# A change to a kernel

A Trainium2 kernel in raw Bass for eight cores. Each change is traced through the code before it is run; then its result is given, and at the end why.

## The inputs

From the reference program:

~~~python
D_MODEL = 1024
BATCH = 1
SEQ = 512
DEPTH = 2
CHUNK = 64
N_MIXERS = 2
N_A_LAYERS = (DEPTH + 1) // 2
N_B_LAYERS = DEPTH // 2
EPS = 1e-6
NEG_INF = -1e30
GMLP_CHUNK = 128
GMLP_FFN = 6 * D_MODEL
GMLP_HALF = GMLP_FFN // 2
GMLP_GROUPS = 8
GMLP_GROUP_WIDTH = GMLP_HALF // GMLP_GROUPS
HEAD_DIM = 64
N_Q_HEADS = D_MODEL // HEAD_DIM
N_KV_HEADS = 4
Q_PER_KV = N_Q_HEADS // N_KV_HEADS
Q_WIDTH = N_Q_HEADS * HEAD_DIM
KV_WIDTH = N_KV_HEADS * HEAD_DIM
WINDOW = 128
WINDOW_CHUNKS = WINDOW // CHUNK
ROPE_THETA = 10000.0
PEER_HEADS = 8
PEER_KEYS = 128
PEER_EXPERTS = PEER_KEYS * PEER_KEYS
PEER_QUERY_DIM = 256
PEER_HALF = PEER_QUERY_DIM // 2
PEER_TOPK = 16
PEER_TOKEN_BLOCK = 128
kernel_name = "hybrid_gmlp_swa_sink_peer_stream"
_drawn_inputs = setup_inputs
def setup_inputs(seed: int = 0) -> dict:
    key = jax.random.key(seed)
    ks = jax.random.split(key, 24)
    f32 = jnp.float32
    nrm = lambda k, shape, scale: jax.random.normal(k, shape, f32) * scale
    return {
        "x": nrm(ks[0], (BATCH, SEQ, D_MODEL), 1.0),
        "mix_norm_g": 1.0 + nrm(ks[1], (DEPTH, D_MODEL), 0.01),
        "ffn_norm_g": 1.0 + nrm(ks[2], (DEPTH, D_MODEL), 0.01),
        "gmlp_w_in": nrm(ks[3], (N_A_LAYERS, D_MODEL, GMLP_FFN), D_MODEL ** -0.5),
        "gmlp_b_in": nrm(ks[4], (N_A_LAYERS, GMLP_FFN), 0.01),
        "gmlp_ln_g": 1.0 + nrm(ks[5], (N_A_LAYERS, GMLP_HALF), 0.01),
        "gmlp_ln_b": nrm(ks[6], (N_A_LAYERS, GMLP_HALF), 0.01),
        "gmlp_w_s": nrm(ks[7], (N_A_LAYERS, GMLP_GROUPS, GMLP_CHUNK, GMLP_CHUNK), 0.5 * GMLP_CHUNK ** -0.5),
        "gmlp_b_s": 1.0 + nrm(ks[8], (N_A_LAYERS, GMLP_GROUPS, GMLP_CHUNK), 0.1),
        "gmlp_w_out": nrm(ks[9], (N_A_LAYERS, GMLP_HALF, D_MODEL), GMLP_HALF ** -0.5),
        "gmlp_b_out": nrm(ks[10], (N_A_LAYERS, D_MODEL), 0.01),
        "attn_w_qkv": nrm(ks[11], (N_B_LAYERS, D_MODEL, Q_WIDTH + 2 * KV_WIDTH), D_MODEL ** -0.5),
        "attn_b_qkv": nrm(ks[12], (N_B_LAYERS, Q_WIDTH + 2 * KV_WIDTH), 0.01),
        "attn_q_gain": 1.0 + nrm(ks[13], (N_B_LAYERS, HEAD_DIM), 0.01),
        "attn_k_gain": 1.0 + nrm(ks[14], (N_B_LAYERS, HEAD_DIM), 0.01),
        "attn_sinks": nrm(ks[15], (N_B_LAYERS, N_Q_HEADS), 0.5),
        "attn_w_o": nrm(ks[16], (N_B_LAYERS, Q_WIDTH, D_MODEL), Q_WIDTH ** -0.5),
        "attn_b_o": nrm(ks[17], (N_B_LAYERS, D_MODEL), 0.01),
        "peer_w_query": nrm(ks[18], (DEPTH, D_MODEL, PEER_HEADS * PEER_QUERY_DIM), D_MODEL ** -0.5),
        "peer_keys_1": nrm(ks[19], (DEPTH, PEER_KEYS, PEER_HALF), PEER_HALF ** -0.5),
        "peer_keys_2": nrm(ks[20], (DEPTH, PEER_KEYS, PEER_HALF), PEER_HALF ** -0.5),
        "peer_expert_u": nrm(ks[21], (DEPTH, PEER_EXPERTS, D_MODEL), D_MODEL ** -0.5),
        "peer_expert_v": nrm(ks[22], (DEPTH, PEER_EXPERTS, D_MODEL), PEER_HEADS ** -0.5),
    }
def setup_inputs(seed=0):
    import zlib
    import numpy as np
    out = dict(_drawn_inputs(seed))
    spreads = {}
    factors = {'gmlp_ln_g': 4.025,
     'gmlp_ln_b': 4.073,
     'attn_b_qkv': 3.53,
     'attn_q_gain': 8.0,
     'attn_k_gain': 8.0,
     'attn_sinks': 8.0,
     'attn_b_o': 3.815}
    for name, (base, spread) in spreads.items():
        noise = np.random.default_rng([zlib.crc32(name.encode()), seed]).standard_normal(out[name].shape)
        drawn = base * np.exp(spread * noise) if base else spread * noise
        out[name] = __import__('jax').numpy.asarray(drawn.astype(out[name].dtype))
    for name, factor in factors.items():
        out[name] = (out[name] * factor).astype(out[name].dtype)
    return out
~~~

## The kernel

This version passes the check below. Parts that the changes do not touch are left out, as marked.

~~~python
from contextlib import ExitStack
import concourse.bass as bass
import numpy as np
from concourse import mybir
ALU = mybir.AluOpType
ACT = mybir.ActivationFunctionType
F32 = mybir.dt.float32
BF16 = mybir.dt.bfloat16
U32 = mybir.dt.uint32
AX_X = mybir.AxisListType.X
P = 128
CORES = 8
SEQ = 512
D = 1024
KT = D // P
OWN = SEQ // CORES
HALF = 3072
GROUPS = 8
FT = HALF // P
FT_GROUP = FT // GROUPS
HD = 64
SLOTS = 8
QK_HEADS = SLOTS + 4
PH = 8
TOPK = 16
NKEYS = 128
EXPERTS = NKEYS * NKEYS
EPS = 1e-6
NEG = -1e30
LOWEST = -3.0e38
CH = 4096
NV = NU = NOUT = HALF // 512
C_V, C_U, C_OUT = 0, NV, NV + NU
NSPLIT = NV + NU + NOUT
ROWSUM_AFTER = 4
D_Q0, D_KV, D_Q, D_WO, D_Q1 = 0, 4, 5, 7, 9
NDIRECT = 13
CHUNKS = NSPLIT + NDIRECT
RAW = 4
WSP = 3
U_RING, V_RING, DIAGS = 8, 6, 8
ARENA = 18504
ROUNDS = [PH, PH // 2]
PIECE = TOPK // 2
WEIGHED = TOPK // 4
AHEAD = 2
COL_GAIN, COL_UB, COL_LNG, COL_LNB, NCOLS = 0, 32, 56, 80, 104
def build(nc, x_main, x_prev, stream, columns, rows, v_bias, mix_main, mix_prev, b_s, peer_gain, keys,
          u_table0, v_table0, u_table1, v_table1, qkv_bias, qk_gain, rope, key_mask, sinks, out):
    u_tables, v_tables = [u_table0, u_table1], [v_table0, v_table1]
    with ExitStack() as ctx:
        def sb(name, shape, dt=F32):
            return ctx.enter_context(nc.sbuf_tensor(name, shape, dt))
        sems = {}
        def sem(name):
            if name not in sems:
                sems[name] = ctx.enter_context(nc.semaphore(name))
            return sems[name]
        xres = sb("xres", [P, D])
        raw = [sb(f"raw{b}", [P, CH]) for b in range(RAW)]
        wsp = [sb(f"wsp{b}", [P, CH]) for b in range(WSP)]
        cols = sb("cols", [P, NCOLS])
        bias_row = sb("bias_row", [1, D])
        gain_b = sb("gain_b", [P, D])
        spread_row = gain_b[0:1, :]
        ident = sb("ident", [P, P])
        twin = sb("twin", [P, P])
        ones = sb("ones", [P, P])
        iota16 = sb("iota16", [P, TOPK])
        epsilon = sb("epsilon", [P, 1])
        keysT = sb("keysT", [P, 2, 2, NKEYS])
        small = sb("small", [P, 64])
        junk = sb("junk", [P, D])
        arena = sb("arena", [P, ARENA])
        acc = ctx.enter_context(nc.psum_tensor("acc", [P, D], F32))
        mid = ctx.enter_context(nc.psum_tensor("mid", [P, D], F32))
        pb = {i: ctx.enter_context(nc.psum_tensor(f"bank{i}", [P, 512], F32)) for i in range(4, 8)}
        accs = [acc[:, 0:512], acc[:, 512:1024]]
        mids = [mid[:, 0:512], mid[:, 512:1024]]
        class Area:
            def __init__(self):
                self.at = 0
            def take(self, words, dt=F32):
                a = arena[:, self.at:self.at + words]
                self.at += words
                assert self.at <= ARENA, self.at
                return a if dt == F32 else a.bitcast(dt)
        a = Area()
        vm = a.take(HALF)
        ve = a.take(NV * 256).rearrange("p (c n) -> p c n", c=NV)
        u_T = a.take(HALF).rearrange("p (f t) -> p f t", f=FT)
        vbias = a.take(HALF)
        mix_add = vbias.rearrange("p (f t) -> p f t", f=FT)
        wm = a.take(1024).rearrange("p (g i) -> p g i", g=GROUPS)
        wp = a.take(1024).rearrange("p (g i) -> p g i", g=GROUPS)
        rowsum = a.take(1024).rearrange("p (g i) -> p g i", g=GROUPS)
        bs_b = a.take(1024).rearrange("p (g i) -> p g i", g=GROUPS)
        hT = [a.take(512, BF16).rearrange("p (k t) -> p k t", k=KT) for _ in range(2)]
        heT = [a.take(256, BF16).rearrange("p (k t) -> p k t", k=KT) for _ in range(2)]
        yf = [a.take(512) for _ in range(2)]
        y_T = [[a.take(256, BF16).rearrange("p (f t) -> p f t", f=4) for _ in range(2)] for _ in range(2)]
        bn_m = a.take(36).rearrange("p (c s) -> p c s", c=NV)
        bn_e = a.take(36).rearrange("p (c s) -> p c s", c=NV)
        xe = vm[0:OWN, 0:D]
        xn, xen = u_T.rearrange("p f t -> p (f t)")[:, 0:D], u_T.rearrange("p f t -> p (f t)")[0:OWN, D:2 * D]
        hTf = u_T.rearrange("p f t -> p (f t)")[:, 2 * D:3 * D].rearrange("p (k t) -> p k t", k=KT)
        heTf = vm[:, D:D + 512].rearrange("p (k t) -> p k t", k=KT)
        a = Area()
        u_rows = [a.take(D) for _ in range(U_RING)]
        v_rows = [a.take(D) for _ in range(V_RING)]
        diag = [a.take(P) for _ in range(DIAGS)]
        xT = a.take(D)
        q_T = a.take(2 * 256).rearrange("p (b n) -> p b n", b=2)
        q_rows = [a.take(256) for _ in range(2)]
        expert = a.take(P, U32).rearrange("p (r k) -> p r k", r=PH)
        dots = a.take(P).rearrange("p (r k) -> p r k", r=PH)
        gates = a.take(P).rearrange("p (r k) -> p r k", r=PH)
        best = a.take(P).rearrange("p (r k) -> p r k", r=PH)
        spare = junk[:, 0:256].rearrange("p (s n) -> p s n", s=2)
        cand = junk[:, 256:512]
        spare_c = junk[:, 512:768]
        routing = sb("routing", [P, 232])
        topv = routing[:, 0:32].rearrange("p (s k) -> p s k", s=2)
        topi = routing[:, 32:64].bitcast(U32).rearrange("p (s k) -> p s k", s=2)
        topf = routing[:, 64:96].rearrange("p (s k) -> p s k", s=2)
        bestp = routing[:, 96:112].bitcast(U32)
        place = routing[:, 112:128].bitcast(U32).rearrange("p (s k) -> p s k", s=2)
        placef = routing[:, 144:160]
        chosen = routing[:, 176:192].rearrange("p (s k) -> p s k", s=2)
        hot = junk[:, 768:1024].rearrange("p (k j) -> p k j", j=TOPK)
        nbest = routing[:, 208:216]
        gsum = routing[:, 216:224]
        grec = routing[:, 224:232]
        a = Area()
        bqkv = a.take(1024)
        rope_c = a.take(QK_HEADS * HD).rearrange("p (h d) -> p h d", d=HD)
        rope_s = a.take(QK_HEADS * HD).rearrange("p (h d) -> p h d", d=HD)
        mask = a.take(512)
        sink = a.take(SLOTS)
        qkg = a.take(2 * HD).rearrange("p (s d) -> p s d", s=2)
        rope_t = a.take(2 * HD).rearrange("p (s d) -> p s d", s=4)
        assert a.at <= U_RING * D
        qkv = a.take(1024)
        turned = a.take(QK_HEADS * HD)
        t_c = a.take(QK_HEADS * HD)
        t_s = a.take(QK_HEADS * HD)
        squares = a.take(QK_HEADS * HD)
        qk_T = a.take(768).rearrange("p (b t) -> p b t", b=6)
        prob = a.take(1024).rearrange("p (r b k) -> p r b k", r=2, b=4)
        prob_T = a.take(1024).rearrange("p (r b t) -> p r b t", r=2, b=4)
        attn_T = a.take(512).rearrange("p (z b t) -> p z b t", z=2, b=4)
        x1c = a.take(512)
        head_ss, head_rt, head_rs = a.take(12), a.take(12), a.take(12)
        smax, nmax, ssum, esink, srec = (a.take(8) for _ in range(5))
        assert a.at <= (U_RING + V_RING) * D
        x2c = xres[:, 0:512]
        ss, root, rstd = small[:, 0:8], small[:, 8:16], small[:, 16:24]
        mv_m, mv_e = small[:, 24:26], small[:, 26:28]
        mean_e, dev_e, sd, rs = small[:, 28:29], small[:, 29:30], small[:, 30:32], small[:, 32:34]
        raw_loaded = [sem(f"raw_loaded{b}") for b in range(RAW)]
        wide_loaded = [sem(f"wide_loaded{b}") for b in range(WSP)]
        hi_done, lo_done = sem("hi_done"), sem("lo_done")
        split_used = sem("split_used")
        class Chain:
            def __init__(self, eng, name):
                self.eng, self.sem, self.n = eng, sem(name), 0
            def link(self, ins):
                ins.then_inc(self.sem, 1)
                self.n += 1
                self.eng.wait_ge(self.sem, self.n)
        def direct_place(i):
            b = i % (RAW + WSP)
            if b < RAW:
                r = (NSPLIT + b) % RAW
                before = (NSPLIT + b - r) // RAW
                return raw[r], raw_loaded[r], before + i // (RAW + WSP)
            return wsp[b - RAW], wide_loaded[b - RAW], i // (RAW + WSP)
        def direct(i, inner):
            return direct_place(i)[0][:, :].rearrange("p (k n) -> p k n", n=inner)
        def parts(c):
            w = wsp[c % WSP]
            return [w[:, 0:CH // 2].bitcast(BF16), w[:, CH // 2:CH].bitcast(BF16)]
        def mix_bank(c, f):
            bank = pb[4 + c % 2] if f // 2 else mids[c % 2]
            return bank[:, P * (f % 2):P * (f % 2) + P]
        block = ctx.enter_context(nc.Block())
        @block.sync
# ... lines 188 to 244 left out
        def _(pool):
            pool.dma_start(cols[:, :], columns).then_inc(sem("cols_loaded"), 16)
            nc.gpsimd.memset(ident[:, :], 0.0).then_inc(sem("pool_chain"), 1)
            nc.gpsimd.memset(twin[:, :], 0.0).then_inc(sem("pool_chain"), 1)
            nc.gpsimd.memset(ones[:, :], 1.0).then_inc(sem("ones_ready"), 1)
            pool.wait_ge(sem("pool_chain"), 2)
            nc.gpsimd.affine_select(out=ident[:, :], in_=ident[:, :], pattern=[[-1, P]], compare_op=ALU.not_equal,
                                    fill=1.0, base=0, channel_multiplier=1).then_inc(sem("ident_ready"), 1)
            for n, base in enumerate((0, OWN, -OWN)):
# ... lines 254 to 256 left out
            nc.gpsimd.iota(iota16[:, :], [[1, TOPK]], base=0, channel_multiplier=0,
                           allow_small_or_imprecise_dtypes=True).then_inc(sem("iota_ready"), 1)
            pool.wait_ge(raw_loaded[2], 16)
            pool.dma_start(wm, mix_main).then_inc(sem("mix_loaded"), 16)
            pool.dma_start(wp, mix_prev).then_inc(sem("mix_loaded"), 16)
            pool.dma_start(bias_row[:, :], rows[0:1, :]).then_inc(sem("rows_loaded"), 16)
            pool.dma_start(keysT[:, :, :, :], keys).then_inc(sem("keys_loaded"), 16)
            pool.wait_ge(sem("row_spread"), 2)
            pool.dma_start(spread_row[:, :], peer_gain[0:1, :]).then_inc(sem("gain_loaded0"), 16)
# ... lines 266 to 285 left out
            def rotation_tables():
                pool.wait_ge(sem("rope_loaded"), 32)
                for w, heads in enumerate((slice(0, SLOTS), slice(SLOTS, QK_HEADS))):
                    n = heads.stop - heads.start
                    for side in range(2):
                        at = slice(HD // 2 * side, HD // 2 * (side + 1))
                        g = qkg[:, w, at].unsqueeze(1).broadcast_to([P, n, HD // 2])
                        for t, table in enumerate((rope_c, rope_s)):
                            angle = rope_t[:, 2 * w + t, :].unsqueeze(1).broadcast_to([P, n, HD // 2])
                            nc.gpsimd.tensor_tensor(table[:, heads, at], g, angle, ALU.mult).then_inc(sem("rope_ready"), 1)
            def gathers(layer):
                n, rounds = f"{layer}", ROUNDS[layer]
                def gather_u(r, k):
                    g = r * TOPK + k
                    if k % PIECE == 0:
                        pool.wait_ge(sem("expert_ready" + n), g // PIECE + 1)
                    if g >= U_RING:
                        pool.wait_ge(sem("dot_done" + n), g - U_RING + 1)
                    pool.indirect_dma_start(u_rows[g % U_RING], None, u_tables[layer],
                                            bass.IndirectOffsetOnAxis(ap=expert[:, r, k:k + 1], axis=0)) \
                        .then_inc(sem(f"u_loaded{g % U_RING}"), 16)
                def gather_v(r, k):
                    g = r * TOPK + k
                    if g >= V_RING:
                        pool.wait_ge(sem("row_added" + n), g - V_RING + 1)
                    pool.indirect_dma_start(v_rows[g % V_RING], None, v_tables[layer],
                                            bass.IndirectOffsetOnAxis(ap=expert[:, r, k:k + 1], axis=0)) \
                        .then_inc(sem(f"v_loaded{g % V_RING}"), 16)
# ... lines 314 to 327 left out
        def _(act):
            chain = Chain(act, "act_chain")
            link = chain.link
            def split_hi(c, halves=(0, 1)):
                if c >= WSP:
                    act.wait_ge(split_used, c - WSP + 1)
                for h in halves:
                    if c == 0 and h == 0:
                        act.wait_ge(sem("first_half_loaded"), 16)
                    else:
                        act.wait_ge(raw_loaded[c % RAW], 16 * (c // RAW + 1))
                    at = slice(CH // 2 * h, CH // 2 * h + CH // 2)
                    nc.scalar.copy(parts(c)[0][:, at], raw[c % RAW][:, at]).then_inc(hi_done, 1)
            def first_norm():
# ... lines 342 to 357 left out
                for half in range(2):
                    act.wait_ge(sem("row_spread"), half + 1)
                    nc.scalar.copy(bs_b[:, 4 * half:4 * half + 4, :].rearrange("p g i -> p (g i)"), accs[half]) \
                        .then_inc(sem("bs_ready"), 1)
            def gmlp():
                for c in range(NV):
                    split_hi(c + WSP)
                    if c == ROWSUM_AFTER + 1:
                        act.wait_ge(sem("rowsum_mm"), 1)
                        for half in range(2):
                            nc.scalar.copy(rowsum[:, 4 * half:4 * half + 4, :].rearrange("p g i -> p (g i)"), accs[half]) \
                                .then_inc(sem("rowsum_ready"), 1)
                    act.wait_ge(sem("v_biased"), 3 * c + 1)
# ... lines 371 to 374 left out
                def y_hi(c):
                    act.wait_ge(sem("y_ready"), c + 1)
                    if c >= 2:
                        act.wait_ge(split_used, C_OUT + c - 1)
                    nc.scalar.copy(y_T[c % 2][0].rearrange("p f t -> p (f t)"), yf[c % 2]).then_inc(sem("y_hi"), 1)
# ... lines 380 to 427 left out
            def queries(layer):
                for r in range(AHEAD):
                    query(layer, r)
            def expert_weights(layer):
                n, rounds = f"{layer}", ROUNDS[layer]
                def gate_exp(r):
                    act.wait_ge(sem("best_ready" + n), r + 1)
                    nc.scalar.activation(gates[:, r, :], best[:, r, :], ACT.Exp, bias=nbest[:, r:r + 1],
                                         scale=rstd[:, 2 + 2 * layer:3 + 2 * layer], accum_out=gsum[:, r:r + 1]).then_inc(sem("gate_exp" + n), 1)
                gate_exp(0)
                for i in range(TOPK // WEIGHED * rounds):
                    r, k0 = WEIGHED * i // TOPK, WEIGHED * i % TOPK
                    at = slice(k0, k0 + WEIGHED)
                    if k0 == 0 and r + AHEAD < rounds:
                        query(layer, r + AHEAD)
                    act.wait_ge(sem("dot_done" + n), WEIGHED * (i + 1))
                    nc.scalar.activation(dots[:, r, at], dots[:, r, at], ACT.Gelu_apprx_tanh).then_inc(sem("dot_gelu" + n), 1)
                    if k0 == PIECE and r + 1 < rounds:
                        gate_exp(r + 1)
                    act.wait_ge(sem("weight_ready" + n), i + 1)
                    for k in range(k0, k0 + WEIGHED):
# ... lines 449 to 451 left out
                        m = P if layer == 0 else OWN
                        same = ident if layer == 0 else twin
                        nc.scalar.activation(diag[g % DIAGS][:, 0:m], same[:, 0:m], ACT.Copy,
                                             scale=dots[:, r, k:k + 1]).then_inc(sem("diag_ready" + n), 1)
            def attention():
                act.wait_ge(sem("x1_ready"), 2)
                nc.scalar.activation(junk[:, :], xres[:, :], ACT.Square, accum_out=ss[:, 3:4]).then_inc(sem("attn_ss"), 1)
                act.wait_ge(sem("attn_ss"), 1)
                nc.scalar.activation(root[:, 3:4], ss[:, 3:4], ACT.Sqrt, scale=1.0 / D, bias=epsilon[:, 0:1])
                act.wait_ge(sem("attn_twin"), 1)
                nc.scalar.activation(root[:, 5:6], mids[0][:, 0:1], ACT.Sqrt, scale=1.0 / D,
                                     bias=epsilon[:, 0:1]).then_inc(sem("attn_root"), 1)
                for n in range(3):
                    at = slice(4 * n, 4 * n + 4)
                    act.wait_ge(sem("qkv_ready"), n + 1)
                    w = slice(HD * at.start, HD * at.stop)
                    nc.scalar.activation(squares[:, w], qkv[:, w], ACT.Square).then_inc(sem("heads_squared"), 1)
                    act.wait_ge(sem("head_ss"), n + 1)
                    nc.scalar.activation(head_rt[:, at], head_ss[:, at], ACT.Sqrt, scale=1.0 / HD,
                                         bias=epsilon[:, 0:1]).then_inc(sem("head_root"), 1)
                act.wait_ge(sem("q_tr"), 1)
                nc.scalar.copy(qk_T[:, 0:4, :].rearrange("p b t -> p (b t)"), pb[4][:, :]).then_inc(sem("q_T"), 1)
                act.wait_ge(sem("k_tr"), 1)
                nc.scalar.copy(qk_T[:, 4:6, :].rearrange("p b t -> p (b t)"), pb[5][:, 0:256]).then_inc(sem("k_T"), 1)
                for r in range(2):
                    act.wait_ge(sem("max_ready"), r + 1)
                    for b in range(4):
                        i = 4 * r + b
                        nc.scalar.activation(prob[:, r, b, :], mids[r][:, P * b:P * b + P], ACT.Exp, scale=HD ** -0.5,
                                             bias=nmax[:, i:i + 1], accum_out=ssum[:, i:i + 1])
                    nc.scalar.activation(esink[:, 4 * r:4 * r + 4], esink[:, 4 * r:4 * r + 4], ACT.Exp) \
                        .then_inc(sem("prob_exp"), 1)
                for r in range(2):
                    act.wait_ge(sem("prob_tr"), r + 1)
                    nc.scalar.copy(prob_T[:, r, :, :].rearrange("p b t -> p (b t)"), pb[4 + r][:, :]) \
                        .then_inc(sem("prob_T"), 1)
                for z, bank in enumerate((pb[6], mids[0])):
                    act.wait_ge(sem("pv_mm"), z + 1)
                    nc.scalar.copy(attn_T[:, z, :, :].rearrange("p b t -> p (b t)"), bank[:, 0:256]).then_inc(sem("attn_T"), 1)
# ... lines 491 to 502 left out
        def _(dve):
            chain = Chain(dve, "dve_chain")
            link = chain.link
            def split_lo(c, halves=(0, 1)):
                for h in halves:
                    dve.wait_ge(hi_done, 2 * c + h + 1)
                    at = slice(CH // 2 * h, CH // 2 * h + CH // 2)
                    nc.vector.tensor_tensor(parts(c)[1][:, at], raw[c % RAW][:, at], parts(c)[0][:, at],
                                            ALU.subtract).then_inc(lo_done, 1)
            def gain_tiles(j, k0, n, tok):
                return cols[:, COL_GAIN + KT * j + k0:COL_GAIN + KT * j + k0 + n].unsqueeze(2).broadcast_to([P, n, tok])
# ... lines 514 to 534 left out
            def v_stats(c):
                dve.wait_ge(sem("v_gelu"), 2 * c + 2)
                nc.vector.bn_stats(bn_m[:, c, :], vm[:, 512 * c:512 * c + 512])
                return nc.vector.bn_stats(bn_e[:, c, :], ve[:, c, :])
            def gmlp():
# ... lines 540 to 558 left out
                def y(c, between=None):
# ... lines 560 to 564 left out
                    for f in range(4):
                        ft = 4 * c + f
                        last = nc.vector.scalar_tensor_tensor(
                            y_[:, P * f:P * f + P], mix_bank(c, f),
                            cols[:, COL_LNG + ft:COL_LNG + ft + 1], mix_add[:, ft, :], ALU.mult, ALU.add)
                    last.then_inc(sem("mix_scaled"), 1)
                    dve.wait_ge(sem("mix_scaled"), c + 1)
                    dve.wait_ge(sem("u_ready"), 4 * c + 4)
# ... lines 573 to 609 left out
            def add_acc(done, name):
                for half in range(2):
                    at = slice(512 * half, 512 * half + 512)
                    dve.wait_ge(sem(done), half + 1)
                    nc.vector.tensor_tensor(xres[:, at], xres[:, at], accs[half], ALU.add).then_inc(sem(name), 1)
            def transposed(name, j):
                x_ = xT.rearrange("p (k t) -> p k t", k=KT)
                for half in range(2):
                    dve.wait_ge(sem(name + "_tr"), half + 1)
                    nc.vector.tensor_tensor(x_[:, 4 * half:4 * half + 4, :],
                                            pb[4 + half][:, :].rearrange("p (k t) -> p k t", k=4),
                                            gain_tiles(j, 4 * half, 4, P), ALU.mult).then_inc(sem(name + "_T"), 1)
            def peer_rstd(layer):
                n, col = f"{layer}", 2 + 2 * layer
                dve.wait_ge(sem("peer_root" + n), 1)
                nc.vector.reciprocal(rstd[:, col:col + 1], root[:, col:col + 1]).then_inc(sem("rstd_ready" + n), 1)
# ... lines 626 to 637 left out
            def route(layer, r):
# ... lines 639 to 643 left out
                for s in range(2):
                    last = nc.vector.max(topv[:, s, first], scores[s])
                link(last)
                for s in range(2):
                    last = nc.vector.match_replace(left[s], topv[:, s, first], scores[s], LOWEST)
                last.then_inc(sem("rest_ready"), 1)
                for s in range(2):
                    last = nc.vector.max_index(topi[:, s, first], topv[:, s, first], scores[s])
                last.then_inc(sem("score_used" + n), 1)
                dve.wait_ge(sem("rest_ready"), routed)
                for s in range(2):
                    last = nc.vector.max(topv[:, s, second], left[s])
                link(last)
                nc.vector.tensor_tensor(cand.rearrange("p (a b) -> p a b", a=TOPK),
                                        topv[:, 0, :].unsqueeze(2).broadcast_to([P, TOPK, TOPK]),
                                        topv[:, 1, :].unsqueeze(1).broadcast_to([P, TOPK, TOPK]), ALU.add) \
                    .then_inc(sem("cand_ready"), 1)
                for s in range(2):
                    last = nc.vector.max_index(topi[:, s, second], topv[:, s, second], left[s])
                last.then_inc(sem("places_ready"), 1)
                dve.wait_ge(sem("cand_ready"), routed)
                def pick(at):
# ... lines 666 to 688 left out
            def retrieve(layer):
# ... lines 690 to 694 left out
                for r in range(rounds):
                    for k in range(TOPK):
# ... lines 697 to 708 left out
                        nc.vector.scalar_tensor_tensor(dots[:, r, at], dots[:, r, at], grec[:, r:r + 1], gates[:, r, at],
                                                       ALU.mult, ALU.mult).then_inc(sem("weight_ready" + n), 1)
                        if k == PIECE - 1 and r + 1 < rounds:
                            route(layer, r + 1)
            def attention():
                transposed("x1", 2)
                dve.wait_ge(sem("attn_root"), 1)
                nc.vector.reciprocal(rstd[:, 3:4], root[:, 3:4])
                link(nc.vector.reciprocal(rstd[:, 5:6], root[:, 5:6]))
                dve.wait_ge(sem("attn_loaded"), 16 * 4)
                def rotated(n, at):
                    w = slice(HD * at.start, HD * at.stop)
                    heads = at.stop - at.start
                    def view(t):
                        return t[:, w].rearrange("p (h d) -> p h d", d=HD)
                    half = HD // 2
                    nc.vector.tensor_tensor(view(t_c), view(qkv), rope_c[:, at, :], ALU.mult)
                    link(nc.vector.tensor_tensor(view(t_s), view(qkv), rope_s[:, at, :], ALU.mult))
                    nc.vector.tensor_tensor(view(turned)[:, :, 0:half], view(t_c)[:, :, 0:half], view(t_s)[:, :, half:],
                                            ALU.subtract)
                    nc.vector.tensor_tensor(view(turned)[:, :, half:], view(t_c)[:, :, half:], view(t_s)[:, :, 0:half],
                                            ALU.add)
                    dve.wait_ge(sem("heads_squared"), n + 1)
                    nc.vector.tensor_reduce(head_ss[:, at], view(squares), AX_X, ALU.add).then_inc(sem("head_ss"), 1)
                    dve.wait_ge(sem("head_root"), n + 1)
                    link(nc.vector.reciprocal(head_rs[:, at], head_rt[:, at]))
                    nc.vector.tensor_tensor(view(turned), view(turned),
                                            head_rs[:, at].unsqueeze(2).broadcast_to([P, heads, HD]), ALU.mult) \
                        .then_inc(sem("turned"), 1)
                dve.wait_ge(sem("rope_ready"), 8)
                for h, bank in enumerate((pb[7], pb[5])):
                    at = slice(256 * h, 256 * h + 256)
                    dve.wait_ge(sem("q_proj"), h + 1)
                    nc.vector.scalar_tensor_tensor(qkv[:, at], bank[:, 0:256], rstd[:, 5:6], bqkv[:, at],
                                                   ALU.mult, ALU.add).then_inc(sem("qkv_ready"), 1)
                    dve.wait_ge(sem("qkv_ready"), h + 1)
                    rotated(h, slice(4 * h, 4 * h + 4))
                dve.wait_ge(sem("kv_mm"), 1)
                nc.vector.scalar_tensor_tensor(qkv[:, 512:768], pb[6][:, 0:256], rstd[:, 3:4], bqkv[:, 512:768],
                                               ALU.mult, ALU.add).then_inc(sem("qkv_ready"), 1)
                dve.wait_ge(sem("qkv_ready"), 3)
                rotated(2, slice(SLOTS, QK_HEADS))
                dve.wait_ge(sem("qk_mm"), 1)
                for r in range(2):
                    at = slice(4 * r, 4 * r + 4)
                    link(nc.vector.tensor_reduce(smax[:, at], mids[r].rearrange("p (b k) -> p b k", b=4), AX_X, ALU.max))
                    link(nc.vector.scalar_tensor_tensor(smax[:, at], smax[:, at], HD ** -0.5, sink[:, at], ALU.mult, ALU.max))
                    nc.vector.tensor_tensor(esink[:, at], sink[:, at], smax[:, at], ALU.subtract)
                    nc.vector.tensor_scalar(nmax[:, at], smax[:, at], -1.0, None, ALU.mult).then_inc(sem("max_ready"), 1)
                for r in range(2):
                    at = slice(4 * r, 4 * r + 4)
                    dve.wait_ge(sem("prob_exp"), r + 1)
                    link(nc.vector.tensor_tensor(ssum[:, at], ssum[:, at], esink[:, at], ALU.add))
                    link(nc.vector.reciprocal(srec[:, at], ssum[:, at]))
                    nc.vector.tensor_tensor(prob[:, r, :, :], prob[:, r, :, :],
                                            srec[:, at].unsqueeze(2).broadcast_to([P, 4, P]), ALU.mult) \
                        .then_inc(sem("prob_ready"), 1)
                dve.wait_ge(sem("kv_mm"), 2)
                nc.vector.scalar_tensor_tensor(qkv[:, 768:1024], accs[0][:, 0:256], rstd[:, 3:4], bqkv[:, 768:1024],
                                               ALU.mult, ALU.add).then_inc(sem("qkv_ready"), 1)
                dve.wait_ge(sem("wo_mm"), 1)
                dve.wait_ge(sem("x1c_loaded"), 32)
                nc.vector.tensor_tensor(x2c, x1c[:, :], pb[7][:, :], ALU.add).then_inc(sem("x2_ready"), 1)
            def x2_transposed():
                dve.wait_ge(sem("x2_tr"), 1)
                g = cols[:, COL_GAIN + 3 * KT:COL_GAIN + 4 * KT].rearrange("p (z b) -> p b z", z=2)
                for z in range(2):
                    last = nc.vector.tensor_tensor(
                        xT[:, 0:512].rearrange("p (b z t) -> p b z t", b=4, z=2)[:, :, z, :],
                        pb[4][:, :].rearrange("p (b z t) -> p b z t", b=4, z=2)[:, :, z, :],
                        g[:, :, z].unsqueeze(2).broadcast_to([P, 4, OWN]), ALU.mult)
                last.then_inc(sem("x2_T"), 1)
            nc.vector.memset(epsilon[:, :], EPS).then_inc(sem("epsilon_ready"), 1)
            first_norm()
# ... lines 783 to 794 left out
            dve.wait_ge(sem("peer_out1"), 1)
            nc.vector.tensor_tensor(x2c, x2c, accs[0], ALU.add).then_inc(sem("out_ready"), 1)
        @block.tensor
        def _(pe):
            HIGH, LOW = ((0, 0), (1, 0)), ((0, 1),)
            def first_norm():
                pe.wait_ge(sem("ident_ready"), 1)
                pe.wait_ge(sem("xn_ready"), 1)
                for half in range(2):
                    for k in range(4):
                        f = 4 * half + k
                        last = nc.tensor.transpose(mids[half][:, P * k:P * k + P], xn[:, P * f:P * f + P], ident[:, :])
                    last.then_inc(sem("hT_tr"), 1)
                pe.wait_ge(sem("xn_ready"), 2)
                for f in range(KT):
                    last = nc.tensor.transpose(pb[4][:, OWN * f:OWN * f + OWN], xen[:, P * f:P * f + P],
                                               ident[0:OWN, 0:OWN])
                last.then_inc(sem("hT_tr"), 1)
            def spread(loaded):
                pe.wait_ge(sem(loaded), 16)
                for half in range(2):
                    nc.tensor.matmul(accs[half], ones[0:1, :], spread_row[0:1, 512 * half:512 * half + 512],
                                     start=True, stop=True).then_inc(sem("row_spread"), 1)
            def mix_sums():
                pe.wait_ge(sem("mix_folded"), 2)
                pe.wait_ge(sem("bs_ready"), 2)
                for half in range(2):
                    at = slice(4 * half, 4 * half + 4)
                    last = nc.tensor.matmul(accs[half], ones[:, :], rowsum[:, at, :].rearrange("p g i -> p (g i)"),
                                            start=True, stop=True)
                last.then_inc(sem("rowsum_mm"), 1)
            def v_chunk(c):
                bank, bank_e = mids[c % 2], pb[4 + c % 2]
# ... lines 828 to 830 left out
                for i, (a_, b) in enumerate(HIGH + LOW):
                    for k in range(KT):
                        if k % 4 == 0:
                            pe.wait_ge(lo_done if b else hi_done, 2 * (C_V + c) + k // 4 + 1)
                            if c == 0:
                                pe.wait_ge(sem("hT_lo" if a_ else "hT_hi"), k // 4 + 1)
                        mm = nc.tensor.matmul(bank, hT[a_][:, k, :], w[b][:, k, :],
                                              start=i == 0 and k == 0, stop=i == 2 and k == KT - 1)
                mm.then_inc(sem("v_mm"), 1)
                if c == 0:
                    pe.wait_ge(sem("hT_lo"), 3)
                for first, combos in ((True, HIGH), (False, LOW)):
                    for k in range(KT):
                        for i, (a_, b) in enumerate(combos):
                            for z in range(2):
                                mm = nc.tensor.matmul(bank_e[OWN * z:OWN * z + OWN, 0:256], heT[a_][:, k, :],
                                                      w[b][:, k, 256 * z:256 * z + 256],
                                                      start=first and k == 0 and i == 0, stop=not first and k == KT - 1)
                mm.then_inc(split_used, 1)
            def u_chunk(c):
                bank = pb[6 + c % 2]
                if c >= 2:
                    pe.wait_ge(sem("u_ready"), 4 * (c - 1))
                w = [p_.rearrange("p (k n) -> p k n", n=512) for p_ in parts(C_U + c)]
                pe.wait_ge(lo_done, 2 * (C_U + c) + 2)
                for f in range(4):
                    at = slice(P * f, P * f + P)
                    for k in range(KT):
                        for i, (a_, b) in enumerate(HIGH + LOW):
                            mm = nc.tensor.matmul(bank[:, at], w[b][:, k, at], hT[a_][:, k, :],
                                                  start=k == 0 and i == 0, stop=k == KT - 1 and i == 2)
                mm.then_inc(split_used, 1)
            def mix(c):
                if c >= 2:
                    pe.wait_ge(sem("mix_scaled"), c - 1)
                pe.wait_ge(sem("vn_ready"), c + 2)
                for f in range(4):
                    ft, z = 4 * c + f, f // 2
                    g = ft // FT_GROUP
                    rows_ = slice(OWN * z, OWN * z + OWN)
                    nc.tensor.matmul(mix_bank(c, f), vm[:, P * ft:P * ft + P], wm[:, g, :], start=True, stop=False)
                    mm = nc.tensor.matmul(mix_bank(c, f), ve[rows_, c, P * (f % 2):P * (f % 2) + P], wp[rows_, g, :],
                                          start=False, stop=True)
                mm.then_inc(sem("mix_mm"), 1)
            def out_chunk(c):
                w = [p_.rearrange("p (f n) -> p f n", n=D) for p_ in parts(C_OUT + c)]
                if c == 0:
                    pe.wait_ge(sem("rows_loaded"), 16)
                    pe.wait_ge(sem("rowsum_ready"), 2)
                    for half in range(2):
                        nc.tensor.matmul(accs[half], ones[0:1, :], bias_row[0:1, 512 * half:512 * half + 512],
                                         start=True, stop=False)
                pe.wait_ge(sem("y_lo"), c + 1)
                pe.wait_ge(lo_done, 2 * (C_OUT + c) + 2)
                for half in range(2):
                    for f in range(4):
                        for i, (a_, b) in enumerate(HIGH + LOW):
                            mm = nc.tensor.matmul(accs[half], y_T[c % 2][a_][:, f, :], w[b][:, f, 512 * half:512 * half + 512],
                                                  start=False, stop=c == NOUT - 1 and f == 3 and i == 2)
                    if c == NOUT - 1:
                        mm.then_inc(sem("gmlp_out"), 1)
                if c < NOUT - 1:
                    mm.then_inc(split_used, 1)
            def gmlp():
                for c in range(NV):
                    v_chunk(c)
                    if c == ROWSUM_AFTER:
                        mix_sums()
                for c in range(NU):
                    if c == NU - 1:
                        mix(0)
                    u_chunk(c)
                    if c == 1:
                        pe.wait_ge(sem("twin_ready"), 3)
                        pe.wait_ge(sem("e_mean"), 1)
                        nc.tensor.matmul(pb[4][:, 0:2], twin[:, :], mv_e, start=True, stop=True).then_inc(sem("e_mean_twin"), 1)
                    if c == 2:
                        pe.wait_ge(sem("e_dev"), 1)
                        nc.tensor.matmul(pb[4][:, 2:3], twin[:, :], dev_e, start=True, stop=True).then_inc(sem("e_var"), 1)
                mix(1)
                for c in range(NOUT):
                    if c + 2 < NOUT:
                        mix(c + 2)
                    out_chunk(c)
            def transpose_rows(ready, name):
                for half in range(2):
                    pe.wait_ge(sem(ready), half + 1)
                    for k in range(4):
                        f = 4 * half + k
                        last = nc.tensor.transpose(pb[4 + half][:, P * k:P * k + P], xres[:, P * f:P * f + P], ident[:, :])
                    last.then_inc(sem(name + "_tr"), 1)
            def wait_direct(i):
                _b, loaded, before = direct_place(i)
                pe.wait_ge(loaded, 16 * (before + 1))
            def query(layer, r):
                n, bank = f"{layer}", pb[4 + r % 2]
                if layer == 0:
                    x_ = xT.rearrange("p (k t) -> p k t", k=KT)
                    wait_direct(D_Q0 + r // 2)
                    w = direct(D_Q0 + r // 2, 512)
                    for s in range(2):
                        at = 256 * (r % 2) + P * s
                        for k in range(KT):
                            if r == 0 and s == 0 and k % 4 == 0:
                                pe.wait_ge(sem("x0_T"), k // 4 + 1)
                            mm = nc.tensor.matmul(bank[:, P * s:P * s + P], w[:, k, at:at + P], x_[:, k, :],
                                                  start=k == 0, stop=k == KT - 1)
                    mm.then_inc(sem("q_mm0"), 1)
                else:
                    x_ = xT[:, 0:512].rearrange("p (b z t) -> p b z t", b=4, z=2)
                    wait_direct(D_Q1 + r)
                    w = direct(D_Q1 + r, 512)
                    for k in range(KT):
                        for z in range(2):
                            mm = nc.tensor.matmul(bank[OWN * z:OWN * z + OWN, 0:256], x_[:, k % 4, k // 4, :],
                                                  w[:, k, 256 * z:256 * z + 256], start=k == 0, stop=k == KT - 1)
                    mm.then_inc(sem("q_mm1"), 1)
                    pe.wait_ge(sem("q_rows_ready"), r + 1)
                    for s in range(2):
                        mm = nc.tensor.transpose(bank[:, 256 + P * s:256 + P * s + P], q_rows[r % 2][:, P * s:P * s + P], ident[:, :])
                    mm.then_inc(sem("q_rows_tr"), 1)
                pe.wait_ge(sem("q_ready" + n), r + 1)
                if r >= 2:
                    pe.wait_ge(sem("score_used" + n), r - 1)
                for s in range(2):
                    mm = nc.tensor.matmul(pb[6 + r % 2][:, P * s:P * s + P], q_T[:, r % 2, P * s:P * s + P], keysT[:, layer, s, :],
                                          start=True, stop=True)
                mm.then_inc(sem("score_mm" + n), 1)
            def queries(layer):
                if layer == 0:
                    pe.wait_ge(sem("keys_loaded"), 16)
                else:
                    pe.wait_ge(sem("x2_T"), 1)
                for r in range(AHEAD):
                    query(layer, r)
                    if layer == 0 and r == 0:
                        spread("gain_loaded0")
                    if layer and r == 0:
                        for half in range(2):
                            rows_ = slice(OWN * half, OWN * half + OWN)
                            nc.tensor.matmul(mids[half], twin[rows_, :], x2c[rows_, :], start=True, stop=True) \
                                .then_inc(sem("x2_twin"), 1)
            def add_rows(layer):
                n, last = f"{layer}", ROUNDS[layer] * TOPK - 1
                for g in range(last + 1):
                    if g % TOPK == 0 and g // TOPK + AHEAD < ROUNDS[layer]:
                        query(layer, g // TOPK + AHEAD)
                    before = -(-(ROUNDS[0] * TOPK - g % V_RING) // V_RING) * layer
                    pe.wait_ge(sem("diag_ready" + n), g + 1)
                    pe.wait_ge(sem(f"v_loaded{g % V_RING}"), 16 * (before + g // V_RING + 1))
                    for half in range(2):
                        at = slice(OWN * half, OWN * half + OWN)
                        dst, weights = (accs[half], diag[g % DIAGS][:, :]) if layer == 0 else \
                            (accs[0][at, :], diag[g % DIAGS][:, 0:OWN])
                        mm = nc.tensor.matmul(dst, weights, v_rows[g % V_RING][:, 512 * half:512 * half + 512],
                                              start=g == 0, stop=g == last)
                        if g == last and (half or layer == 0):
                            mm.then_inc(sem("peer_out" + n), 1)
                    if g < last:
                        mm.then_inc(sem("row_added" + n), 1)
            def attention():
                transpose_rows("x1_ready", "x1")
                pe.wait_ge(sem("attn_ss"), 1)
                nc.tensor.matmul(mids[0][:, 0:1], twin[0:OWN, :], ss[0:OWN, 3:4], start=True, stop=True) \
                    .then_inc(sem("attn_twin"), 1)
                x_ = xT.rearrange("p (k t) -> p k t", k=KT)
                for i in range(2):
                    wait_direct(D_Q + i)
                for h, bank in enumerate((pb[7], pb[5])):
                    for k in range(KT):
                        if h == 0 and k % 4 == 0:
                            pe.wait_ge(sem("x1_T"), k // 4 + 1)
                        for z in range(2):
                            mm = nc.tensor.matmul(bank[OWN * z:OWN * z + OWN, 0:256], x_[:, k, 0:OWN],
                                                  direct(D_Q + z, 512)[:, k, 256 * h:256 * h + 256],
                                                  start=k == 0, stop=k == KT - 1)
                    mm.then_inc(sem("q_proj"), 1)
                def keys_or_values(bank, at):
                    w = direct(D_KV, 256)
                    for k in range(KT):
                        mm = nc.tensor.matmul(bank[:, 0:256], x_[:, k, :], w[:, at + k, :], start=k == 0, stop=k == KT - 1)
                    mm.then_inc(sem("kv_mm"), 1)
                wait_direct(D_KV)
                keys_or_values(pb[6], 0)
                pe.wait_ge(sem("mask_loaded"), 32)
                pe.wait_ge(sem("attn_root"), 1)
                for r in range(2):
                    for z in range(2):
                        at = slice(HD * r, HD * r + 1)
                        nc.tensor.matmul(mids[r][OWN * z:OWN * z + OWN, :], ones[at, 0:OWN], mask[at, :], start=True, stop=False)
                pe.wait_ge(sem("attn_row_loaded"), 16)
                pe.wait_ge(sem("qkv_ready"), 1)
                for z in range(2):
                    nc.tensor.matmul(pb[7][OWN * z:OWN * z + OWN, :], ones[0:1, 0:OWN],
                                     bias_row[0:1, 512 * z:512 * z + 512], start=True, stop=False)
                for b in range(4):
                    if b % 2 == 0:
                        pe.wait_ge(sem("turned"), b // 2 + 1)
                    mm = nc.tensor.transpose(pb[4][:, P * b:P * b + P], turned[:, P * b:P * b + P], ident[:, :])
                mm.then_inc(sem("q_tr"), 1)
                pe.wait_ge(sem("turned"), 3)
                for b in range(2):
                    at = HD * SLOTS + P * b
                    mm = nc.tensor.transpose(pb[5][:, P * b:P * b + P], turned[:, at:at + P], ident[:, :])
                mm.then_inc(sem("k_tr"), 1)
                pe.wait_ge(sem("k_T"), 1)
                pe.wait_ge(sem("q_T"), 1)
                for b in range(4):
                    for z in range(2):
                        for r in range(2):
                            rows_ = slice(HD * r, HD * r + HD)
                            mm = nc.tensor.matmul(mids[r][OWN * z:OWN * z + OWN, P * b:P * b + P],
                                                  qk_T[rows_, b, OWN * z:OWN * z + OWN], qk_T[rows_, 4 + z, :],
                                                  start=False, stop=b == 3)
                mm.then_inc(sem("qk_mm"), 1)
                pe.wait_ge(sem("values_loaded"), 16)
                keys_or_values(accs[0], KT)
                for r in range(2):
                    pe.wait_ge(sem("prob_ready"), r + 1)
                    for b in range(4):
                        mm = nc.tensor.transpose(pb[4 + r][:, P * b:P * b + P], prob[:, r, b, :], ident[:, :])
                    mm.then_inc(sem("prob_tr"), 1)
                pe.wait_ge(sem("qkv_ready"), 4)
                pe.wait_ge(sem("prob_T"), 2)
                for z, bank in enumerate((pb[6], mids[0])):
                    for r in range(2):
                        kv = HD * SLOTS + 256 + HD * (2 * z + r)
                        mm = nc.tensor.matmul(bank[HD * r:HD * r + HD, 0:256], qkv[:, kv:kv + HD],
                                              prob_T[:, r, :, OWN * z:OWN * z + OWN], start=True, stop=True)
                    mm.then_inc(sem("pv_mm"), 1)
                for i in range(2):
                    wait_direct(D_WO + i)
                for k in range(KT):
                    if k % 4 == 0:
                        pe.wait_ge(sem("attn_T"), k // 4 + 1)
                    for z in range(2):
                        mm = nc.tensor.matmul(pb[7][OWN * z:OWN * z + OWN, :], attn_T[:, k // 4, k % 4, :],
                                              direct(D_WO + z, 512)[:, k, :], start=False, stop=k == KT - 1)
                mm.then_inc(sem("wo_mm"), 1)
                pe.wait_ge(sem("x2_ready"), 1)
                for b in range(4):
                    mm = nc.tensor.transpose(pb[4][:, P * b:P * b + P], x2c[:, P * b:P * b + P], ident[:, :])
                mm.then_inc(sem("x2_tr"), 1)
                pe.wait_ge(sem("peer_ss1"), 1)
                nc.tensor.matmul(pb[5][:, 0:1], twin[:, :], ss[:, 4:5], start=True, stop=True).then_inc(sem("ss_twin1"), 1)
            first_norm()
            pe.wait_ge(sem("ones_ready"), 1)
            spread("bs_loaded")
            gmlp()
            transpose_rows("x0_ready", "x0")
            queries(0)
            add_rows(0)
            attention()
            queries(1)
            add_rows(1)
def kernel(**inputs):
    import concourse.bacc as bacc
    from concourse.bass_utils import run_bass_kernel_spmd
    def get(name):
        return np.asarray(inputs[name])
    def columns(w, n=512):
        return w.reshape(KT, P, -1, n).transpose(2, 1, 0, 3).reshape(-1, P, CH)
    order = np.array([8 * z + 4 * r + b for z in range(2) for b in range(4) for r in range(2)])
    q_cols = (order[:, None] * HD + np.arange(HD)[None, :]).ravel()
    width = order.size * HD
    stream = np.empty((CHUNKS, P, CH), np.float32)
    w_in = get("gmlp_w_in")[0]
    stream[C_V:C_V + NV] = columns(w_in[:, HALF:])
    stream[C_U:C_U + NU] = columns(w_in[:, :HALF])
    stream[C_OUT:C_OUT + NOUT] = get("gmlp_w_out")[0].reshape(NOUT, 4, P, D).transpose(0, 2, 1, 3).reshape(NOUT, P, CH)
    w_qkv, w_q = get("attn_w_qkv")[0], get("peer_w_query")
    at = NSPLIT
    stream[at + D_Q0:at + D_Q0 + 4] = columns(w_q[0])
    stream[at + D_KV] = np.concatenate(list(w_qkv[:, width:].reshape(KT, P, 2, 256).transpose(2, 1, 0, 3).reshape(2, P, CH // 2)), 1)
    stream[at + D_Q:at + D_Q + 2] = columns(w_qkv[:, q_cols])
    stream[at + D_WO:at + D_WO + 2] = columns(get("attn_w_o")[0][q_cols, :])
    pairs = w_q[1].reshape(D, 2, PH // 2, 256).transpose(0, 2, 1, 3).reshape(D, -1)
    stream[at + D_Q1:at + D_Q1 + 4] = columns(pairs)
    mix_g, ffn_g = get("mix_norm_g"), get("ffn_norm_g")
    b_in = get("gmlp_b_in")[0]
    def by_partition(v):
        return v.reshape(-1, P).T
    cols = np.concatenate([by_partition(v) for v in (mix_g[0], ffn_g[0], mix_g[1], ffn_g[1], b_in[:HALF],
                                                     get("gmlp_ln_g")[0], get("gmlp_ln_b")[0])], 1)
    b_qkv = get("attn_b_qkv")[0]
    keys = np.stack([get("peer_keys_1"), get("peer_keys_2")], 1).transpose(3, 0, 1, 2)
    shared = {
        "stream": stream,
        "columns": cols,
        "rows": np.stack([get("gmlp_b_out")[0], get("attn_b_o")[0]]),
        "v_bias": b_in[HALF:],
        "peer_gain": ffn_g,
        "keys": keys,
        "u_table0": get("peer_expert_u")[0], "v_table0": get("peer_expert_v")[0],
        "u_table1": get("peer_expert_u")[1], "v_table1": get("peer_expert_v")[1],
        "qkv_bias": np.stack([np.concatenate([b_qkv[:width][q_cols].reshape(2, -1)[z], b_qkv[width:]]) for z in range(2)]),
        "qk_gain": np.concatenate([get("attn_q_gain")[0], get("attn_k_gain")[0]]),
        "sinks": get("attn_sinks")[0].reshape(2, SLOTS),
    }
    shared = {k: np.ascontiguousarray(v) for k, v in shared.items()}
    x = get("x").reshape(CORES, OWN, D)
# ... lines 1132 to 1141 left out
        main, before = np.zeros((GROUPS, P, P), np.float32), np.zeros((GROUPS, OWN, P), np.float32)
# ... lines 1143 to 1169 left out
    args = [nc.dram_tensor(f"in_{k}", in_maps[0][f"in_{k}"].shape, F32, kind="ExternalInput").ap() for k in names]
    out = nc.dram_tensor("out", (OWN, D), F32, kind="ExternalOutput").ap()
# ... lines 1172 to 1175 left out
~~~

## The check

Each version is built for the chip and then run in the instruction-level simulator with its race detector on. The run must end, and the outputs must be finite and agree with the reference within bounds. A version can fail by a data race, a semaphore race, a deadlock, NaN or inf, wrong values, a read of memory that it has not written, or a refusal by the build. The simulator fills memory that was never written with NaN and refuses most reads of bytes that still belong to an earlier tile.

## Change 1, to the kernel above

~~~diff
--- before.py
+++ after.py
@@ -44,6 +44,7 @@
 PIECE = TOPK // 2
 WEIGHED = TOPK // 4
 AHEAD = 2
+FILLERS, BARE = 10, 8
 COL_GAIN, COL_UB, COL_LNG, COL_LNB, NCOLS = 0, 32, 56, 80, 104
 def build(nc, x_main, x_prev, stream, columns, rows, v_bias, mix_main, mix_prev, b_s, peer_gain, keys,
           u_table0, v_table0, u_table1, v_table1, qkv_bias, qk_gain, rope, key_mask, sinks, out):
@@ -970,6 +971,10 @@
                             rows_ = slice(OWN * half, OWN * half + OWN)
                             nc.tensor.matmul(mids[half], twin[rows_, :], x2c[rows_, :], start=True, stop=True) \
                                 .then_inc(sem("x2_twin"), 1)
+            def keep_warm():
+                warm = ones[:, :].bitcast(BF16)
+                for _ in range(FILLERS):
+                    nc.tensor.matmul(accs[1][:, 0:256], ident[:, 0:OWN].bitcast(BF16), warm, start=True, stop=True)
             def add_rows(layer):
                 n, last = f"{layer}", ROUNDS[layer] * TOPK - 1
                 for g in range(last + 1):
@@ -988,6 +993,8 @@
                             mm.then_inc(sem("peer_out" + n), 1)
                     if g < last:
                         mm.then_inc(sem("row_added" + n), 1)
+                    if layer and g <= last - BARE:
+                        keep_warm()
             def attention():
                 transpose_rows("x1_ready", "x1")
                 pe.wait_ge(sem("attn_ss"), 1)
~~~

### Trace

1. Diff, in order.
   - Hunk 1 adds the globals `FILLERS, BARE = 10, 8`.
   - Hunk 2 defines `keep_warm()` on PE: ten matmuls into `accs[1][:, 0:256]`, stationary `ident[:, 0:OWN].bitcast(BF16)`, moving `ones[:, :].bitcast(BF16)`, start and stop both true, no wait and no increment.
   - Hunk 3 calls it in `add_rows` under `if layer and g <= last - BARE`, after the `row_added` increment.

2. Trip counts. Layer 0 has `layer` = 0, so nothing is added there. For layer 1, `ROUNDS[1]` = 4, so `last` = 63 and the condition holds for g = 0 to 55. That is 56 calls and 560 matmuls. For g = 56 to 63 the loop is bare, and `peer_out1` is still incremented at g = 63, half 1.

3. Are the operands legal? `ident[:, 0:64]` is 64 fp32 words per partition, so 128 bf16 elements: K = 128, M = 128. `ones[:, :]` is 128 words, so 256 bf16 elements: N = 256. The output is [128, 256] fp32, 1024 bytes, inside one 2 KiB bank. Both operands are bf16 from SBUF, as in `v_chunk`, where `hT` and `parts(...)` are bitcast the same way. N is under the 512 limit. The space and dtype rules hold.

4. Which bank is written? `acc` is [P, 1024] fp32, two banks. `accs[0]` is words 0 to 511 and `accs[1]` is words 512 to 1023, so the filler lies in the second bank. The live layer 1 group is `(accs[0][at, :], diag[g % DIAGS][:, 0:OWN])`, in the first.

5. Could the filler's `start=True` wipe the running sum? At g = 0, half 0 starts partitions 0 to 63 and half 1 partitions 64 to 127, both in bank 0. Ten fillers follow, then g = 1 accumulates with start false. The Trainium skill says a first matmul clears written-bits only in the bank of its own output, over the quadrants written. Bank 0's bits survive, at g = 1, at g = 30 and at g = 55 alike.

6. Does anyone still read `accs[1]` when the first filler runs? The last PE write to it is `add_rows(0)`, half 1. `add_acc` reads `accs[half]` and increments its `name` semaphore per half. Its call is in the omitted part, but `attention()` on PE begins with `transpose_rows("x1_ready", "x1")`, which waits `x1_ready` up to 2 before transposing half 1 of the updated `xres`. PE reaches `add_rows(1)` only after that. In `attention` the only `acc` use is `keys_or_values(accs[0], KT)`, bank 0. `queries(1)` puts `x2_twin` into `mids` and the scores into `pb[6 + r % 2]`. `spread`, the other writer of both halves, runs with `gain_loaded0` in layer 0 only. No printed later reader of `accs[1]` exists: the final add reads `accs[0]` after `peer_out1`.

7. Are the inputs written and stable? `ident` is finished by `affine_select(...)` with `ident_ready`, awaited in `first_norm`. `ones` is a memset with `ones_ready`, awaited before `spread`. No printed line rewrites either; ACT only reads `ident` and `twin` when building `diag`. In bf16 each fp32 1.0 splits into 0.0 and 1.0, so the filler results are small integers and no NaN arises.

8. Could `mm` be overwritten and the wrong instruction signal? `keep_warm` assigns no `mm`; its results are dropped. `row_added1` is attached to the half 1 matmul before the call, and the next trip sets `mm` afresh. The `_` in `for _ in range(FILLERS)` is local to `keep_warm`.

9. Can extra PE work block anything? Trip 0: wait `diag_ready1` ≥ 1 and `v_loaded0`, two matmuls, `row_added1` = 1, fillers. Trip 16 runs `query(1, 3)` as before, with fillers ahead of it; it waits on `q_rows_ready` and `q_ready1`, and neither depends on a filler. At g = 55, `row_added1` reaches 56 before the fillers. No semaphore target moved, so the dependency graph gains no cycle and no increment.

10. Could a filler collide with another engine on a bank? During layer 1 the `score_mm` results sit in pb[6] and pb[7], the queries in pb[4] and pb[5], and `x2_twin` in `mids`. Bodies of `expert_weights`, `route`, `retrieve` and `peer_mid` are partly left out and are not guessed at. PE, whose `add_rows`, `attention` and `queries` are fully printed, leaves nothing in `accs[1]` for them to collect after `x1_ready`.

11. Weighing. No fault was found. The riskiest new access is the write of `accs[1]` over the layer 0 sum; `pe.wait_ge(sem(ready), half + 1)` in `transpose_rows("x1_ready", "x1")` closes it, and the separate bank protects the layer 1 sum. The version is expected to pass.

Verdict before the run: it passes the check (chance of passing: 95 in 100).

### Result

The version passed the check. It also gave the right result on a Trainium2 chip.

## Why change 1 passed

A near version produced NaN or inf:

~~~text
NonfiniteError: keysT has 122 nan elements, 0.1861572265625%
~~~

From that version to this one:

~~~diff
--- before.py
+++ after.py
@@ -45,5 +45,5 @@
 WEIGHED = TOPK // 4
 AHEAD = 2
-FILLERS, BARE = 6, 8
+FILLERS, BARE = 10, 8
 COL_GAIN, COL_UB, COL_LNG, COL_LNB, NCOLS = 0, 32, 56, 80, 104
 def build(nc, x_main, x_prev, stream, columns, rows, v_bias, mix_main, mix_prev, b_s, peer_gain, keys,
@@ -973,7 +973,7 @@
                                 .then_inc(sem("x2_twin"), 1)
             def keep_warm():
-                spare_keys = keysT.rearrange("p l s n -> p (l s n)").bitcast(BF16)[:, 0:512]
+                warm = ones[:, :].bitcast(BF16)
                 for _ in range(FILLERS):
-                    nc.tensor.matmul(accs[1], ident[:, 0:OWN].bitcast(BF16), spare_keys, start=True, stop=True)
+                    nc.tensor.matmul(accs[1][:, 0:256], ident[:, 0:OWN].bitcast(BF16), warm, start=True, stop=True)
             def add_rows(layer):
                 n, last = f"{layer}", ROUNDS[layer] * TOPK - 1
~~~

The risky place is the reinterpreted moving operand. `ones[:, :].bitcast(BF16)` cuts each fp32 word into two bf16 values. An fp32 1.0 is 0x3F800000, so the halves are 0x0000 and 0x3F80, that is 0.0 and 1.0. The stationary `ident[:, 0:OWN].bitcast(BF16)` holds only fp32 0.0 and 1.0, so its halves are finite too.

The near version read `keysT.rearrange("p l s n -> p (l s n)").bitcast(BF16)[:, 0:512]`. The keys are random fp32 numbers, and the low half of each is arbitrary mantissa bits. About one half in 256 has all eight bf16 exponent bits set. The operand has 128 × 512 = 65,536 elements, 32,768 of them low halves, so about 128 non-finite ones are expected. The message's 122 elements are exactly 0.1861572265625% of 65,536, which fits. Unwritten memory is an unlikely cause, because `queries(0)` waits for `keys_loaded` and so few elements are NaN.

The deciding rule is arithmetic on the bit pattern, together with the message's refusal of NaN elements in `keysT`.

The live sum is safe: fillers write `accs[1]`, while layer 1 accumulates in `accs[0]`. The Trainium skill limits a first matmul's clearing of written-bits to its own bank.

The trace in hindsight. Step 7 decided it: each fp32 1.0 "splits into 0.0 and 1.0". Step 5 rightly kept the live sum apart.

Step 6 has a false aside: `spread`, "the other writer of both halves, runs with `gain_loaded0` in layer 0 only". `mix_sums` and `out_chunk` also write both halves, and `spread("bs_loaded")` runs before `gmlp()`. All of these precede `add_rows(1)` in PE's program, so the conclusion stands.

Step 9 lists `q_rows_ready` and `q_ready1` for `query(1, 3)` but leaves out `wait_direct` and `score_used1`. Its account of trip 0 also leaves out `query(1, 2)`, which runs first in that trip, since 0 + `AHEAD` is below `ROUNDS[1]`; no filler has run by then, so the conclusion is unchanged.

The counts of 56 calls and 560 matmuls hold. Steps 6 and 10 rested partly on left-out bodies. The pass settles those ordering doubts for the simulated run, and the correct chip result supports this version there.

To carry over. When a dummy matmul reads fp32 data bitcast to bf16, check that both halves of every word are finite in bf16, and check that its output bank holds no live accumulation.
